# Sliding-window cache copy moved from a closing stage into the two feed-forward blocks

A Trainium2 kernel in raw Bass, reviewed for correctness before it was run.

## The reference

~~~python
import math
import jax, jax.numpy as jnp
from jax import lax
import numpy as np
D_MODEL = 1024
BATCH = 1
SEQ = 2048
DEPTH = 1
DEC_BATCH = 8
DEC_SEQ = 4
PAST_LEN = 2048
PAGE_SIZE = 128
HEAD_DIM = 64
ATT_WIDTH = D_MODEL // 2
ATT_HEADS = ATT_WIDTH // HEAD_DIM
SSM_WIDTH = D_MODEL - ATT_WIDTH
SSM_CH = 16
SSM_GROUPS = SSM_WIDTH // SSM_CH
SSM_STATE = 64
DILATIONS = ((128, 1), (512, 4), (2048, 16))
MAX_SPAN = max(w for w, _ in DILATIONS)
Q_BLOCK = 128
FFN_HIDDEN = -(-8 * D_MODEL // (3 * 256)) * 256
N_MOD = 6
EPS = 1e-6
kernel_name = 'hymba_s5_longnet_decode_step'
def rms_norm(x, gain):
    xf = x.astype(jnp.float32)
    return xf * lax.rsqrt(jnp.mean(xf * xf, axis=-1, keepdims=True) + EPS) * gain.astype(jnp.float32)
def ada_modulation(c, w_ada, b_ada):
    mod = jax.nn.silu(c.astype(jnp.float32)) @ w_ada.astype(jnp.float32) + b_ada.astype(jnp.float32)
    return jnp.split(mod[:, None, :], N_MOD, axis=-1)
def combine_dilations(outs, lses):
    w = jax.nn.softmax(jnp.stack(lses, axis=0), axis=0)
    return jnp.einsum('pbth,pbthd->bthd', w, jnp.stack(outs, axis=0))
def dilated_band_attention(q, k, v, dil, n_back):
    b, s, h, dh = q.shape
    n = s // dil
    n_pad = -(-n // Q_BLOCK) * Q_BLOCK
    nb = n_pad // Q_BLOCK
    z = b * dil
    def to_sub(a):
        a = a.reshape(b, n, dil, h, dh).transpose(0, 2, 1, 3, 4).reshape(z, n, h, dh)
        return jnp.pad(a, ((0, 0), (0, n_pad - n), (0, 0), (0, 0)))
    qs, ks, vs = to_sub(q), to_sub(k), to_sub(v)
    front = ((0, 0), (Q_BLOCK, 0), (0, 0), (0, 0))
    def blocks_with_prev(a):
        a = jnp.pad(a, front)
        prev = a[:, :n_pad].reshape(z, nb, Q_BLOCK, h, dh)
        cur = a[:, Q_BLOCK:].reshape(z, nb, Q_BLOCK, h, dh)
        return jnp.concatenate([prev, cur], axis=2)
    kb, vb = blocks_with_prev(ks), blocks_with_prev(vs)
    qb = qs.reshape(z, nb, Q_BLOCK, h, dh)
    scores = jnp.einsum('znqhd,znkhd->znhqk', qb, kb) * (HEAD_DIM ** -0.5)
    qi = jnp.arange(Q_BLOCK)[:, None]
    ki = jnp.arange(2 * Q_BLOCK)[None, :]
    dist = qi + Q_BLOCK - ki
    blk = jnp.arange(nb)[:, None, None]
    valid = (dist >= 0) & (dist <= n_back) & (blk * Q_BLOCK - Q_BLOCK + ki >= 0)
    scores = jnp.where(valid[None, :, None], scores, -jnp.inf)
    lse = jax.nn.logsumexp(scores, axis=-1)
    p = jnp.exp(scores - lse[..., None])
    o = jnp.einsum('znhqk,znkhd->znqhd', p, vb).reshape(z, n_pad, h, dh)[:, :n]
    lse = lse.transpose(0, 1, 3, 2).reshape(z, n_pad, h)[:, :n]
    o = o.reshape(b, dil, n, h, dh).transpose(0, 2, 1, 3, 4).reshape(b, s, h, dh)
    lse = lse.reshape(b, dil, n, h).transpose(0, 2, 1, 3).reshape(b, s, h)
    return o, lse
def dilated_gather_attention(q, k_all, v_all, n_past):
    t = q.shape[1]
    outs, lses = [], []
    for window, dil in DILATIONS:
        n_back = window // dil
        idx = n_past + jnp.arange(t)[:, None] - dil * jnp.arange(n_back + 1)[None, :]
        valid = idx >= 0
        idx = jnp.maximum(idx, 0)
        kg, vg = k_all[:, idx], v_all[:, idx]
        scores = jnp.einsum('bthd,btmhd->bthm', q, kg) * (HEAD_DIM ** -0.5)
        scores = jnp.where(valid[None, :, None, :], scores, -jnp.inf)
        lse = jax.nn.logsumexp(scores, axis=-1)
        p = jnp.exp(scores - lse[..., None])
        outs.append(jnp.einsum('bthm,btmhd->bthd', p, vg))
        lses.append(lse)
    return combine_dilations(outs, lses)
def attend_prompt(q, k, v):
    outs, lses = [], []
    for window, dil in DILATIONS:
        o, l = dilated_band_attention(q, k, v, dil, window // dil)
        outs.append(o)
        lses.append(l)
    keep = min(MAX_SPAN, q.shape[1])
    return combine_dilations(outs, lses), k[:, -keep:], v[:, -keep:]
def make_sample_attend(cache_k, cache_v):
    def attend(q, k, v):
        n_past, t = cache_k.shape[1], q.shape[1]
        k_all = jnp.concatenate([cache_k.astype(jnp.float32), k], axis=1)
        v_all = jnp.concatenate([cache_v.astype(jnp.float32), v], axis=1)
        o = dilated_gather_attention(q, k_all, v_all, n_past)
        return o, k_all[:, t:], v_all[:, t:]
    return attend
def _linear_combine(left, right):
    a_l, b_l = left
    a_r, b_r = right
    return a_r * a_l, a_r * b_l + b_r
def s5_mixer(u, h0, a_re, a_im, log_dt, b_re, b_im, c_re, c_im, d_skip, w_glu):
    f32 = jnp.float32
    bsz, t, _ = u.shape
    u = u.astype(f32)
    a = lax.complex(a_re.astype(f32), a_im.astype(f32))
    dt = jnp.exp(log_dt.astype(f32))[:, None]
    a_bar = jnp.exp(dt * a)
    b_bar = ((a_bar - 1.0) / a)[..., None] * lax.complex(b_re.astype(f32), b_im.astype(f32))
    c_mat = lax.complex(c_re.astype(f32), c_im.astype(f32))
    ug = u.reshape(bsz, t, SSM_GROUPS, SSM_CH).astype(jnp.complex64)
    bu = jnp.einsum('btgc,gnc->btgn', ug, b_bar)
    if h0 is not None:
        bu = bu.at[:, 0].add(a_bar * h0)
    a_seq = jnp.broadcast_to(a_bar, bu.shape)
    _, h = lax.associative_scan(_linear_combine, (a_seq, bu), axis=1)
    y = jnp.einsum('gcn,btgn->btgc', c_mat, h).real.reshape(bsz, t, SSM_WIDTH) + d_skip.astype(f32) * u
    y = jax.nn.gelu(y)
    y = y * jax.nn.sigmoid(y @ w_glu.astype(f32))
    return y, h[:, -1]
def decoder_layer(x, c, attend, h0, norm1_g, norm2_g, w_ada, b_ada, w_in, q_gain, k_gain,
                  ssm_a_re, ssm_a_im, ssm_log_dt, ssm_b_re, ssm_b_im, ssm_c_re, ssm_c_im, ssm_d, w_glu,
                  attn_out_g, ssm_out_g, w_out, w_gate, w_up, w_down):
    f32 = jnp.float32
    bsz, t, _ = x.shape
    shift1, scale1, gate1, shift2, scale2, gate2 = ada_modulation(c, w_ada, b_ada)
    h = rms_norm(x, norm1_g) * (1.0 + scale1) + shift1
    zcols = h @ w_in.astype(f32)
    q = zcols[..., :ATT_WIDTH].reshape(bsz, t, ATT_HEADS, HEAD_DIM)
    k = zcols[..., ATT_WIDTH:2 * ATT_WIDTH].reshape(bsz, t, ATT_HEADS, HEAD_DIM)
    v = zcols[..., 2 * ATT_WIDTH:3 * ATT_WIDTH].reshape(bsz, t, ATT_HEADS, HEAD_DIM)
    u = zcols[..., 3 * ATT_WIDTH:]
    q = rms_norm(q, q_gain)
    k = rms_norm(k, k_gain)
    o_att, k_keep, v_keep = attend(q, k, v)
    y_ssm, h_last = s5_mixer(u, h0, ssm_a_re, ssm_a_im, ssm_log_dt, ssm_b_re, ssm_b_im,
                             ssm_c_re, ssm_c_im, ssm_d, w_glu)
    merged = jnp.concatenate([rms_norm(o_att.reshape(bsz, t, ATT_WIDTH), attn_out_g),
                              rms_norm(y_ssm, ssm_out_g)], axis=-1)
    x1 = x.astype(f32) + gate1 * (merged @ w_out.astype(f32))
    h2 = rms_norm(x1, norm2_g) * (1.0 + scale2) + shift2
    ff = (jax.nn.silu(h2 @ w_gate.astype(f32)) * (h2 @ w_up.astype(f32))) @ w_down.astype(f32)
    y = x1 + gate2 * ff
    return y.astype(x.dtype), k_keep, v_keep, h_last
def setup_inputs(seed: int = 0) -> dict:
    key = jax.random.key(seed)
    ks = jax.random.split(key, 32)
    f32 = jnp.float32
    L = DEPTH
    n_buf = min(MAX_SPAN, PAST_LEN)
    def nrm(k, shape, scale):
        return jax.random.normal(k, shape, f32) * scale
    n_idx = jnp.arange(SSM_STATE, dtype=f32)
    return {
        'x_prompt': nrm(ks[0], (BATCH, SEQ, D_MODEL), 1.0),
        'x_sample': nrm(ks[1], (DEC_BATCH, DEC_SEQ, D_MODEL), 1.0),
        'cache_k': nrm(ks[2], (L, DEC_BATCH, n_buf, ATT_HEADS, HEAD_DIM), 1.0),
        'cache_v': nrm(ks[3], (L, DEC_BATCH, n_buf, ATT_HEADS, HEAD_DIM), 1.0),
        'state_ssm_re': nrm(ks[4], (L, DEC_BATCH, SSM_GROUPS, SSM_STATE), 0.3),
        'state_ssm_im': nrm(ks[5], (L, DEC_BATCH, SSM_GROUPS, SSM_STATE), 0.3),
        'c_prompt': nrm(ks[6], (BATCH, D_MODEL), 1.0),
        'c_sample': nrm(ks[7], (DEC_BATCH, D_MODEL), 1.0),
        'norm1_g': 1.0 + nrm(ks[8], (L, D_MODEL), 0.02),
        'norm2_g': 1.0 + nrm(ks[9], (L, D_MODEL), 0.02),
        'w_ada': nrm(ks[10], (L, D_MODEL, N_MOD * D_MODEL), 0.5 * D_MODEL ** -0.5),
        'b_ada': nrm(ks[11], (L, N_MOD * D_MODEL), 0.02),
        'w_in': nrm(ks[12], (L, D_MODEL, 3 * ATT_WIDTH + SSM_WIDTH), D_MODEL ** -0.5),
        'q_gain': 1.0 + nrm(ks[13], (L, HEAD_DIM), 0.02),
        'k_gain': 1.0 + nrm(ks[14], (L, HEAD_DIM), 0.02),
        'ssm_a_re': -0.5 + nrm(ks[15], (L, SSM_GROUPS, SSM_STATE), 0.01),
        'ssm_a_im': math.pi * n_idx + nrm(ks[16], (L, SSM_GROUPS, SSM_STATE), 0.01),
        'ssm_log_dt': jax.random.uniform(ks[17], (L, SSM_GROUPS), f32, math.log(1e-3), math.log(1e-1)),
        'ssm_b_re': nrm(ks[18], (L, SSM_GROUPS, SSM_STATE, SSM_CH), (2 * SSM_CH) ** -0.5),
        'ssm_b_im': nrm(ks[19], (L, SSM_GROUPS, SSM_STATE, SSM_CH), (2 * SSM_CH) ** -0.5),
        'ssm_c_re': nrm(ks[20], (L, SSM_GROUPS, SSM_CH, SSM_STATE), (2 * SSM_STATE) ** -0.5),
        'ssm_c_im': nrm(ks[21], (L, SSM_GROUPS, SSM_CH, SSM_STATE), (2 * SSM_STATE) ** -0.5),
        'ssm_d': nrm(ks[22], (L, SSM_WIDTH), 1.0),
        'w_glu': nrm(ks[23], (L, SSM_WIDTH, SSM_WIDTH), SSM_WIDTH ** -0.5),
        'attn_out_g': 1.0 + nrm(ks[24], (L, ATT_WIDTH), 0.02),
        'ssm_out_g': 1.0 + nrm(ks[25], (L, SSM_WIDTH), 0.02),
        'w_out': nrm(ks[26], (L, D_MODEL, D_MODEL), D_MODEL ** -0.5),
        'w_gate': nrm(ks[27], (L, D_MODEL, FFN_HIDDEN), D_MODEL ** -0.5),
        'w_up': nrm(ks[28], (L, D_MODEL, FFN_HIDDEN), D_MODEL ** -0.5),
        'w_down': nrm(ks[29], (L, FFN_HIDDEN, D_MODEL), FFN_HIDDEN ** -0.5),
    }
def reference(x_prompt, x_sample, cache_k, cache_v, state_ssm_re, state_ssm_im, c_prompt, c_sample,
              norm1_g, norm2_g, w_ada, b_ada, w_in, q_gain, k_gain,
              ssm_a_re, ssm_a_im, ssm_log_dt, ssm_b_re, ssm_b_im, ssm_c_re, ssm_c_im, ssm_d, w_glu,
              attn_out_g, ssm_out_g, w_out, w_gate, w_up, w_down):
    f32 = jnp.float32
    xp, xs = x_prompt, x_sample
    kp_l, vp_l, hp_l, ks_l, vs_l, hs_l = [], [], [], [], [], []
    for layer in range(DEPTH):
        w = tuple(p[layer] for p in (norm1_g, norm2_g, w_ada, b_ada, w_in, q_gain, k_gain,
                                     ssm_a_re, ssm_a_im, ssm_log_dt, ssm_b_re, ssm_b_im, ssm_c_re, ssm_c_im,
                                     ssm_d, w_glu, attn_out_g, ssm_out_g, w_out, w_gate, w_up, w_down))
        xp, kp, vp, hp = decoder_layer(xp, c_prompt, attend_prompt, None, *w)
        h0 = lax.complex(state_ssm_re[layer].astype(f32), state_ssm_im[layer].astype(f32))
        xs, ks_, vs_, hs = decoder_layer(xs, c_sample, make_sample_attend(cache_k[layer], cache_v[layer]), h0, *w)
        kp_l.append(kp); vp_l.append(vp); hp_l.append(hp)
        ks_l.append(ks_); vs_l.append(vs_); hs_l.append(hs)
    hp_all = jnp.stack(hp_l, axis=0)
    hs_all = jnp.stack(hs_l, axis=0)
    return (xp, xs, jnp.stack(kp_l, axis=0), jnp.stack(vp_l, axis=0), hp_all.real, hp_all.imag,
            jnp.stack(ks_l, axis=0), jnp.stack(vs_l, axis=0), hs_all.real, hs_all.imag)
_drawn_inputs = setup_inputs
def setup_inputs(seed=0):
    import zlib
    import numpy as np
    out = dict(_drawn_inputs(seed))
    spreads = {}
    factors = {'norm1_g': 3.086,
     'norm2_g': 8.0,
     'q_gain': 8.0,
     'k_gain': 2.928,
     'ssm_a_re': 3.662,
     'attn_out_g': 8.0,
     'ssm_out_g': 8.0}
    for name, (base, spread) in spreads.items():
        noise = np.random.default_rng([zlib.crc32(name.encode()), seed]).standard_normal(out[name].shape)
        drawn = base * np.exp(spread * noise) if base else spread * noise
        out[name] = __import__('jax').numpy.asarray(drawn.astype(out[name].dtype))
    for name, factor in factors.items():
        out[name] = (out[name] * factor).astype(out[name].dtype)
    return out
~~~

## The kernel before

This version passed the check below.

Parts that the change does not touch are left out, as marked.

~~~python
import concourse.bass as bass
from concourse import mybir
from contextlib import ExitStack
import math
F32 = mybir.dt.float32
ALU = mybir.AluOpType
ACT = mybir.ActivationFunctionType
AX = mybir.AxisListType
D = 1024
SEQ = 2048
NB, TS = 8, 4
NS = NB * TS
ROWS = SEQ + NS
HEADS, HD = 8, 64
AW = HEADS * HD
SW = D - AW
GROUPS, CH, ST = 32, 16, 64
PAST = 2048
FF = 2816
NMOD = 6
EPS = 1e-6
KT = D // 128
# ... lines 23 to 33 left out
class Pool_:
# ... lines 35 to 37 left out
    def sb(self, name, shape, dt=F32):
        return self.ctx.enter_context(self.nc.sbuf_tensor(name + self.suffix, shape, dt))
    def ps(self, name, shape):
        return self.ctx.enter_context(self.nc.psum_tensor(name + self.suffix, shape, F32))
    def sem(self, name):
        handle = self.ctx.enter_context(self.nc.semaphore(name + self.suffix))
        self.nums.append(handle.num)
        return handle
    def clear(self):
# ... lines 47 to 52 left out
        if runs:
            with self.nc.Block() as block:
                @block.gpsimd
                def _(pool):
                    for a, b in runs:
# ... lines 58 to 73 left out
def run_steps(eng, step, sections, mult):
    for first, end, looped in sections:
        if looped:
            with eng.Fori(0, (end - first) // mult) as i:
                for j in range(mult):
                    step(Turn(first + j, i, mult))
# ... lines 80 to 100 left out
def modulation_stage(nc, t, const, w_in_sb, s_win):
    NC = 1 + NB
    CW = 512
    CHUNKS = NMOD * D // CW
    TURNS = CHUNKS // 2
    with ExitStack() as ctx:
        P = Pool_(nc, ctx)
# ... lines 108 to 116 left out
        s_w, s_mm, s_add, s_st = (P.sem2(x) for x in ("m_w", "m_mm", "m_add", "m_st"))
        block = ctx.enter_context(nc.Block())
        w_v = t["w_ada"].rearrange("(k p) n -> p k n", p=128)
        b_v = t["b_ada"].rearrange("(o n) -> o n", o=1)
        @block.sync
        def _(sp):
            sp.dma_start(c_sb[0:1, :], t["c_prompt"]).then_inc(s_c, 16)
            sp.dma_start(c_sb[1:NC, :], t["c_sample"]).then_inc(s_c, 16)
            with sp.Fori(0, TURNS) as i:
                for p in range(2):
                    sp.wait_ge(s_mm[p], i)
# ... lines 128 to 135 left out
        def _(act):
            act.wait_ge(s_c, 32)
            act.activation(c_act[:, :], c_sb[:, :], ACT.Silu).then_inc(s_silu, 1)
            with act.Fori(0, TURNS) as i:
                for p in range(2):
                    act.wait_ge(s_add[p], i + 1)
# ... lines 142 to 145 left out
        def _(pe):
# ... lines 147 to 150 left out
            pe.wait_ge(s_cT, 1)
            with pe.Fori(0, TURNS) as i:
                for p in range(2):
                    pe.wait_ge(s_w[p], i * 32 + 32)
# ... lines 155 to 159 left out
        def _(dve):
            dve.wait_ge(s_cTp, 1)
            dve.tensor_copy(cT[:, :, :], cT_ps[:, 0:KT * NC].rearrange("p (k n) -> p k n", n=NC)).then_inc(s_cT, 1)
            with dve.Fori(0, TURNS) as i:
                for p in range(2):
                    dve.wait_ge(s_mm[p], i + 1)
# ... lines 166 to 174 left out
def projection_stage(nc, t, const, w_in_sb, s_win):
    TILES = SEQ // 128 + 1
    SECTIONS = ((0, TILES - 3, True), (TILES - 3, TILES, False))
    with ExitStack() as ctx:
        P = Pool_(nc, ctx)
        A = P.sb("p_scale", [128, 2, D])
        B = P.sb("p_shift", [128, 2, D])
# ... lines 182 to 197 left out
        S = {n: P.sem2("p_" + n) for n in names}
        s_act, s_dve = P.sem("p_act"), P.sem("p_dve")
        block = ctx.enter_context(nc.Block())
        @block.sync
        def _(sp):
            sp.dma_start(x[:, 0], t["x_prompt"][0:128, :]).then_inc(S["x"][0], 16)
# ... lines 204 to 212 left out
            def step(n):
                r, p, i = rows_of(n), n.slot(2), n.times(1, 2)
                if n.i is not None or n.add + 2 < TILES:
                    load = n + 2
                    sp.wait_ge(S["h"][p], i + 1)
                    sp.dma_start(x[0:rows_of(load), p], t["x_sample"] if is_sample(load) else
                                 t["x_prompt"][tile_rows(load), :]).then_inc(S["x"][p], 16)
                new = is_sample(n)
                rows = slice(0, NS) if new else tile_rows(n)
                sp.wait_ge(S["qkg"][p], i + 1)
                sp.dma_start(t["q"][tile_rows(n), :], qk[0:r, p, 0:AW]).then_inc(S["qks"][p], 16)
                sp.dma_start(t["k_new" if new else "k_prompt"][rows, :], qk[0:r, p, AW:2 * AW]).then_inc(S["qks"][p], 16)
                sp.wait_ge(S["ve"][p], i + 1)
                sp.dma_start(t["v_new" if new else "v_prompt"][rows, :], vu[0:r, p, 0:AW]).then_inc(S["vus"][p], 16)
                sp.wait_ge(S["ue"][p], i + 1)
                sp.dma_start(t["u"][tile_rows(n), :], vu[0:r, p, AW:D]).then_inc(S["vus"][p], 16)
# ... lines 229 to 282 left out
        def _(dve):
# ... lines 284 to 312 left out
            lookahead(dve, ahead, behind, TILES, SECTIONS)
        @block.gpsimd
        def _(pool):
            pool.wait_ge(s_g, 16 * 7)
# ... lines 317 to 323 left out
DILATIONS = ((2048, 16), (512, 4), (128, 1))
QB = 128
assert all(w // d == QB for w, d in DILATIONS)
NEG = -1e30
OROW = AW + 2 * HEADS
def attention_stage(nc, t, const):
    BLOCKS = SEQ // QB
    STEPS = BLOCKS * len(DILATIONS)
    SCALE = HD ** -0.5
    SECTIONS = ((0, 4, False), (4, 16, True), (16, 20, False), (20, 32, True), (32, 36, False),
                (36, 44, True), (44, 48, False))
    LOADS = ((0, 4, False), (4, 16, True), (16, 32, True), (32, 48, True))
# ... lines 336 to 352 left out
    with ExitStack() as ctx:
        P = Pool_(nc, ctx)
# ... lines 355 to 372 left out
        (qT_ps, kT_ps, qT_sb, kT_sb, scored, masked, negmax, exped, pT_ps, pT_dve, pT_act, pv_done, o_sb) = (
            P.sem("a_" + x) for x in ("qTp", "kTp", "qTs", "kTs", "sc", "mk", "nm", "ex", "pTp", "pTd", "pTa", "pv", "ob"))
        block = ctx.enter_context(nc.Block())
        @block.gpsimd
        def _(pool):
            pool.memset(mask[:, :], 0.0).then_inc(mask_made, 1)
# ... lines 379 to 387 left out
            for p in range(2):
                pool.wait_ge(o_stored[p], 16 * STEPS // 2)
        @block.sync
        def _(sp):
            def step(n):
# ... lines 393 to 544 left out
LC = 8
GB = 8
BLKS = GROUPS // GB
NCH = SEQ // LC
HALF = NCH // 128
Z_W, Z_M, Z_C, Z_CJ, Z_T = 0, 2 * GB * 128, 3 * GB * 128, 4 * GB * 128, 5 * GB * 128
Z_COLS = Z_T + 2 * GB * NCH
TWO_PI_HI = 6.28125
TWO_PI_LO = 2 * math.pi - TWO_PI_HI
ROUND = 1.5 * 2.0 ** 23
def bc(ap, shape):
    return ap.broadcast_to(shape)
def state_space_constants_stage(nc, t, const, keep):
    with ExitStack() as ctx:
        P = Pool_(nc, ctx)
# ... lines 560 to 598 left out
        z = t["zc"]
        block = ctx.enter_context(nc.Block())
        @block.sync
        def _(sp):
            for j, name in enumerate(("ssm_a_re", "ssm_a_re", "ssm_a_im", "ssm_a_im")):
# ... lines 604 to 627 left out
        def _(act):
# ... lines 629 to 635 left out
            act.activation(sm[:, SINH, :], sm[:, R, :], ACT.Sin, scale=0.5).then_inc(s_sin, 1)
            with act.Fori(0, BLKS) as i:
                act.wait_ge(d_zw, i * 16)
                for a in range(2):
# ... lines 640 to 642 left out
        def _(pe):
# ... lines 644 to 654 left out
            mm.then_inc(s_cT, 1)
            with pe.Fori(0, BLKS) as i:
                pe.wait_ge(s_wT_out, i * 2)
                for a, w in enumerate((wA, wJ)):
# ... lines 659 to 673 left out
                mm.then_inc(s_mp, 1)
        @block.gpsimd
        def _(pool):
            pool.wait_ge(s_small, 1)
            with pool.Fori(0, BLKS) as i:
                st = Steps(pool, s_pool, i * POOL_STEPS)
                pool.wait_ge(d_zt, i * 16)
# ... lines 681 to 709 left out
        def _(dve):
# ... lines 711 to 781 left out
            base = st.n
            with dve.Fori(0, BLKS) as i:
                st = Steps(dve, s_dve, i * DVE_STEPS + base)
                g0 = bass.ds(i * GB, GB)
# ... lines 786 to 819 left out
POOL_STEPS = 2 + 8 + 7 * 3
DVE_STEPS = 5
def state_space_stage(nc, t, const, keep):
    with ExitStack() as ctx:
        P = Pool_(nc, ctx)
# ... lines 825 to 834 left out
        G = P.sb("y_G", [128, 2, NCH])
        H = P.sb("y_H", [128, 2, 2, NCH + 1])
# ... lines 837 to 851 left out
        (d_u, d_h, d_y, d_f, zeroed, uTp, uTa, uTd, uSs, v_ps, gmul, gsum, scanned, turned, yp, ya, s_blk, finp, fino,
         h0s, hsp, hso, s_dve, s_pe_hs, grouped) = (P.sem("y_" + x) for x in (
             "du", "dh", "dy", "df", "zero", "uTp", "uTa", "uTd", "uSs", "vp", "gm", "gs", "sc", "tu", "yp", "ya", "blk", "fp", "fo",
             "h0s", "hsp", "hso", "dve", "peh", "gr"))
        block = ctx.enter_context(nc.Block())
        up = t["u"][0:SEQ, :].rearrange("(h k s) c -> k h s c", h=HALF, s=LC)
        us = t["u"][SEQ:ROWS, :].rearrange("(b s) c -> b s c", s=TS)
        yp_d = t["y"][0:SEQ, :].rearrange("(h k s) c -> k h s c", h=HALF, s=LC)
        ys_d = t["y"][SEQ:ROWS, :].rearrange("(b s) c -> b s c", s=TS)
        SECTIONS = ((0, BLKS, True),)
        @block.sync
        def _(sp):
            def constants_in(n):
# ... lines 865 to 879 left out
            run_steps(sp, step, ((2, BLKS, True),), 2)
        @block.gpsimd
        def _(pool):
            pool.memset(uSg[:, :, 0:TS, :], 0.0)
# ... lines 884 to 937 left out
        def _(pe):
            pe.wait_ge(zeroed, 1)
            def step(n):
                Z = zc[:, n.slot(2)]
# ... lines 942 to 1039 left out
RUN_STEPS = 5 + GB
def sample_attention_stage(nc, t, const):
    TILES = 9
    NEW = 3 * TS
    COLS = TILES * 128 + NEW
    BANKS = ((0, 512), (512, 1024), (1024, COLS))
    R = TS * HEADS
    PAIRS = AW // 128
    GT = TILES + 1
    SCALE = HD ** -0.5
    SECTIONS = ((0, NB - 2, True), (NB - 2, NB, False))
    with ExitStack() as ctx:
        P = Pool_(nc, ctx)
# ... lines 1053 to 1072 left out
        ps_f = P.ps("b_ps_f", [128, 512])
        d_k, d_v = P.sem2("b_dk"), P.sem2("b_dv")
        (made, s_sel, kTp, kTa, kTd, qm, scored, masked, s_top, shift, exped, pTp, pTs, pvp, rd, omd, fp, fo, d_o) = (P.sem("b_" + x) for x in (
            "made", "s_sel", "kTp", "kTa", "kTd", "qm", "scored", "masked", "top_s", "shift", "exped", "pTp", "pTs", "pvp", "rd", "omd", "fp", "fo", "do"))
        block = ctx.enter_context(nc.Block())
        @block.sync
        def _(sp):
            def step(n):
                p = n.slot(2)
                for name, new, dst, dstn, sem in (("cache_k", "k_new", kt, kn, d_k), ("cache_v", "v_new", vt, vn, d_v)):
                    if sem is d_k:
                        wait(sp, kTp, n.times(GT) - GT)
                    else:
                        wait(sp, pvp, n.times(1) - 1)
                    seq = t[name][bass.ds(n.idx, 1)].squeeze(0)
                    sp.dma_start(dst[:, p, 0:TS, :], seq.rearrange("(n d) c -> n d c", d=16)[:, 0:TS, :]).then_inc(sem[p], 16)
                    sp.dma_start(dst[:, p, TS:2 * TS, :], seq[PAST - 512:, :].rearrange("(n d) c -> n d c", d=4)).then_inc(sem[p], 16)
                    sp.dma_start(dst[:, p, 2 * TS, :], seq[PAST - 128:, :]).then_inc(sem[p], 16)
                    for j in range(3):
                        sp.dma_start(dstn[j * TS:(j + 1) * TS, p, :], t[new][bass.ds(n.times(TS), TS), :]).then_inc(sem[p], 16)
                    if sem is d_k:
                        for j in range(TS):
                            sp.dma_start(q[j * HEADS:(j + 1) * HEADS, p, :],
# ... lines 1096 to 1098 left out
            run_steps(sp, step, ((2, NB, True),), 2)
        @block.gpsimd
        def _(pool):
            pool.memset(mask[:, :], 0.0).then_inc(made, 1)
            pool.wait_ge(made, 1)
            wide = mask[:, 0:2 * TS * 128].rearrange("p (a r k) -> p a r k", a=2, r=TS)
            last = mask[:, 2 * TS * 128:TILES * 128]
            new = mask[:, TILES * 128:].rearrange("p (a k) -> p a k", a=3)
            def select(view, pattern, base, mult):
                pool.affine_select(out=view, in_=view, compare_op=ALU.is_ge, fill=NEG, base=base, pattern=pattern,
                                   channel_multiplier=mult).then_inc(made, 1)
            select(wide, [[0, 2], [HEADS, TS], [0, 128]], HEADS - 1, -1)
            select(last, [[HEADS, 128]], HEADS - 1, -1)
            select(new, [[0, 3], [-HEADS, TS]], 0, 1)
            pool.wait_ge(made, 4)
            select(wide, [[0, 2], [-HEADS, TS], [0, 128]], 0, 1)
            select(new[:, 1:3, :], [[0, 2], [HEADS, TS]], HEADS - 1, -1)
        @block.tensor
        def _(pe):
            ident = const["ident"]
            def transposes(n):
                p = n.slot(2)
                pe.wait_ge(d_k[p], n.times(160, 2) + 160)
                for g in range(GT):
                    wait(pe, (kTa, kTd)[g % 2], n.times(GT // 2) + g // 2)
# ... lines 1124 to 1187 left out
        def _(dve):
# ... lines 1189 to 1196 left out
            def keys_out(n):
                p = n.slot(2)
                dve.wait_ge(d_k[p], n.times(160, 2) + 160)
                wait(dve, kTp, n.times(GT))
                dve.tensor_tensor(qd[:, :].rearrange("p (h d) -> p h d", h=HEADS), q[:, p].rearrange("p (h d) -> p h d", h=HEADS),
# ... lines 1202 to 1235 left out
def mix_stage(nc, t, const):
    TILES = SEQ // 128 + 1
    SECTIONS = ((0, 1, False), (1, TILES - 4, True), (TILES - 4, TILES, False))
    KS = SW // 128
    NP = len(DILATIONS)
    with ExitStack() as ctx:
        P = Pool_(nc, ctx)
# ... lines 1243 to 1274 left out
        (ready, yTp, yTs, gap, expd, merged, oasq, glu, sig, ymd, roots, recips, md, mTp, mTa, mTd, wo, x1d, x1sq, r2, h2d, hTp, hTa, hTd,
         s_dve, s_mul, s_rec, s_fold) = (P.sem("c_" + v) for v in ("ready", "yTp", "yTs", "gap", "expd", "merged", "oasq", "glu_s", "sig", "ymd", "roots",
             "recips", "md", "mTp", "mTa", "mTd", "wo", "x1d", "x1sq", "r2", "h2d", "hTp", "hTa", "hTd", "s_dve", "s_mul", "s_rec", "s_fold"))
        block = ctx.enter_context(nc.Block())
        def wait_store(eng, n):
            p = n.slot(2)
            wait(eng, d_h[1 - p], n.times(16, 2) + (16 if p else 0))
        def exists(n):
            return n.i is not None or 0 <= n.add < TILES
        @block.sync
        def _(sp):
            def load_a(n):
# ... lines 1287 to 1322 left out
            for p in range(2):
                sp.wait_ge(d_1[p], 16 * ((TILES + 1 - p) // 2))
        @block.gpsimd
        def _(pool):
            def store_h(n):
# ... lines 1328 to 1476 left out
                    dve.wait_ge(expd, n.times(1) + 1)
                    st.link(dve.tensor_tensor(wd[:, :, :], wt[:, :, :], ot[:, p, :, AW + HEADS:], ALU.mult))
                    st.link(dve.tensor_tensor(big[:, :], wd[:, 0], wd[:, 1], ALU.add))
                    st.link(dve.tensor_tensor(big[:, :], big[:, :], wd[:, 2], ALU.add))
                    st.link(dve.reciprocal(big[:, :], big[:, :]))
                    st.link(dve.tensor_tensor(wt[:, :, :], wt[:, :, :], bc(big[:, :].unsqueeze(1), [128, NP, HEADS]), ALU.mult))
                    part = [ot[:, p, a, 0:AW].rearrange("p (h d) -> p h d", h=HEADS) for a in range(NP)]
                    for a in range(NP):
                        st.did(dve.tensor_tensor(part[a], part[a], bc(wt[:, a, :].unsqueeze(2), [128, HEADS, HD]), ALU.mult))
                    st.wait()
                    st.link(dve.tensor_tensor(o3, part[0], part[1], ALU.add))
                    dve.tensor_tensor(o3, o3, part[2], ALU.add).then_inc(merged, 1)
                    assert st.n == FOLD
                dve.wait_ge(sig, n.times(1) + 1)
                dve.tensor_tensor(ym[0:r, :], y[0:r, p], sg[0:r, :], ALU.mult).then_inc(ymd, 1)
                dve.wait_ge(roots, n.times(1) + 1)
                dve.reciprocal(ss[0:r, 2, :], ss[0:r, 1, :]).then_inc(recips, 1)
            def halves(n):
                r = rows_of(n)
                dve.wait_ge(hTp, n.times(1) + 1)
                wait_store(dve, n)
                dve.tensor_copy(h2T[:, 4:8, 0:r], ps_h[:, 512:].rearrange("p (k n) -> p k n", n=128)[:, :, 0:r]).then_inc(hTd, 1)
            def mT_out(n):
                r = rows_of(n)
                wait(dve, wo, n.times(1))
                dve.wait_ge(mTp, n.times(1) + 1)
                dve.tensor_copy(mT[:, 4:8, 0:r], ps_mT[:, 512:].rearrange("p (k n) -> p k n", n=128)[:, :, 0:r]).then_inc(mTd, 1)
            def step(n):
                r, p, j = rows_of(n), n.slot(2), 1 if is_sample(n) else 0
                last = n.i is None and n.add == TILES - 1
                if not last:
                    ahead(n + 1)
                dve.wait_ge(wo, n.times(1) + 1)
                wait(dve, d_1[p], n.times(16, 2))
                dve.tensor_tensor(x1[0:r, p], ps_w[0:r, :], gate1[0:r, j], ALU.mult).then_inc(s_mul, 1)
                dve.wait_ge(d_x[p], n.times(16, 2) + 16)
                dve.wait_ge(s_mul, n.times(1) + 1)
                dve.tensor_tensor(x1[0:r, p], x1[0:r, p], x[0:r, p], ALU.add).then_inc(x1d, 1)
                if n.i is not None or n.add > 0:
                    halves(n + -1)
                if not last:
                    mT_out(n + 1)
                dve.wait_ge(r2, n.times(1) + 1)
                dve.reciprocal(s2[0:r, 2:3], s2[0:r, 1:2]).then_inc(s_rec, 1)
                dve.wait_ge(s_rec, n.times(1) + 1)
                wait(dve, hTp, n.times(1))
                dve.scalar_tensor_tensor(h2[0:r, :], x1[0:r, p], s2[0:r, 2:3], A2[0:r, j], ALU.mult, ALU.mult).then_inc(s_dve, 1)
            ahead(Turn(0))
            mT_out(Turn(0))
            run_steps(dve, step, SECTIONS, 2)
            halves(Turn(TILES - 1))
FOLD = 11
def ffn_block(nc, t, const, a, e, cuts):
    HC = FF // 128
    W = e - a
    FULL = W // 128
    TILES = [(j, 128) for j in range(FULL)] + ([(FULL, NS)] if W % 128 else [])
    TURNED = [TILES[g:g + 4] for g in range(0, len(TILES), 4)]
    C, G = len(cuts), len(TURNED)
    DOWN = ((0, 2, False), (2, KT - 2, True), (KT - 2, KT, False))
    with ExitStack() as ctx:
        P = Pool_(nc, ctx, f"_{a}")
        h2T = P.sb("f_h2T", [128, KT, W])
        aT = P.sb("f_aT", [128, HC, W])
        w = P.sb("f_w", [128, 2, 2, KT, 128])
        wd = P.sb("f_wd", [128, 2, HC, 128])
        gate2 = P.sb("f_gate2", [128, 2, D])
        sl = P.sb("f_sl", [128, 2, 512])
        dT = P.sb("f_dT", [128, W])
        xb = P.sb("f_x1", [128, 2, len(TILES), 128])
        yb = P.sb("f_y", [128, 2, len(TILES), 128])
        ps = [[P.ps(f"f_ps{p}{x}", [128, 512]) for x in range(C)] for p in range(2)]
        ps_t = [P.ps(f"f_ps_t{x}", [128, 512]) for x in range(2)]
        d_h, d_g = P.sem("f_dh"), P.sem("f_dg")
        d_w, d_wd, d_x, d_y = P.sem2("f_dw"), P.sem2("f_dwd"), P.sem2("f_dx"), P.sem2("f_dy")
        gated, upped, silued, hidden, down, down_out, turned, scaled, y_done = (
            P.sem("f_" + v) for v in ("gated", "upped", "silued", "hidden", "down", "down_out", "turned", "scaled", "y_done"))
        block = ctx.enter_context(nc.Block())
        XN = 16 * (2 if len(TILES) > FULL else 1)
        def piece(arr, p, arr_t, cols):
            yield arr[:, p, 0:FULL], arr_t[0].rearrange("(j p) n -> p j n", p=128)[:, :, cols]
            if len(TILES) > FULL:
                yield arr[0:NS, p, FULL], arr_t[1][:, cols]
        @block.sync
        def _(sp):
            sp.dma_start(h2T[:, :, :], t["h2T"][:, :, a:e]).then_inc(d_h, 16)
            def load_w(n):
                p = n.slot(2)
                wait(sp, upped, n.times(C) - C)
                cols = bass.ds(n.times(128), 128)
                for j, name in enumerate(("w_gate", "w_up")):
                    sp.dma_start(w[:, p, j], t[name].rearrange("(k p) n -> p k n", p=128)[:, :, cols]).then_inc(d_w[p], 16)
            def load_d(n):
                p = n.slot(2)
                cols = bass.ds(n.times(128), 128)
                wait(sp, down, n.times(C) - C)
                sp.dma_start(wd[:, p], t["w_down"].rearrange("(k p) n -> p k n", p=128)[:, :, cols]).then_inc(d_wd[p], 16)
                wait(sp, y_done, n.times(1) - 1)
                for dst, src in piece(xb, p, (t["x1"][a:a + FULL * 128, :], t["x1"][a + FULL * 128:e, :]), cols):
                    sp.dma_start(dst, src).then_inc(d_x[p], 16)
            load_w(Turn(0))
            load_w(Turn(1))
            for j in range(2):
                load_modulation(sp, t, gate2[0:(128, NS)[j], j], 5, d_g, j == 1)
            load_d(Turn(0))
            load_d(Turn(1))
            run_steps(sp, load_w, ((2, HC, True),), 2)
            run_steps(sp, load_d, ((2, KT, True),), 2)
        @block.tensor
        def _(pe):
            pe.wait_ge(d_h, 16)
            def up(n):
                p = n.slot(2)
                pe.wait_ge(d_w[p], n.times(32, 2) + 32)
                for c, (c0, c1) in enumerate(cuts):
                    wait(pe, hidden, n.times(C) - C + c + 1)
                    for j, sem in enumerate((gated, upped)):
                        for k in range(KT):
                            mm = pe.matmul(ps[j][c][:, 0:c1 - c0], w[:, p, j, k, :], h2T[:, k, c0:c1], start=(k == 0), stop=(k == KT - 1))
                        mm.then_inc(sem, 1)
            def product(n):
                p = n.slot(2)
                pe.wait_ge(d_wd[p], n.times(16, 2) + 16)
                for c, (c0, c1) in enumerate(cuts):
                    wait(pe, down_out, n.times(C) - 2 * C + c + 1)
                    for k in range(HC):
                        mm = pe.matmul(ps[p][c][:, 0:c1 - c0], wd[:, p, k, :], aT[:, k, c0:c1], start=(k == 0), stop=(k == HC - 1))
                    mm.then_inc(down, 1)
            def turn_back(n):
                pe.wait_ge(down_out, n.times(C) + C)
                for g, tiles in enumerate(TURNED):
                    before = g - 1 if g > 1 else max(x for x in range(G) if x % 2 == g) + 1 - G
                    wait(pe, scaled, n.times(G) + before)
                    for j, r in tiles:
                        mm = pe.transpose(ps_t[g % 2][0:r, (j % 4) * 128:(j % 4 + 1) * 128], dT[:, j * 128:j * 128 + r], const["ident"][:, :])
                    mm.then_inc(turned, 1)
            run_steps(pe, up, ((0, 2, False), (2, HC, True)), 2)
            pe.wait_ge(hidden, HC * C)
            product(Turn(0))
            def step(n):
                if n.i is not None or n.add < KT - 1:
                    product(n + 1)
                turn_back(n)
            run_steps(pe, step, DOWN, 2)
        @block.scalar
        def _(act):
            def silu(n):
                for c, (c0, c1) in enumerate(cuts):
                    q = (n.add * C + c) % 2
                    act.wait_ge(gated, n.times(C) + c + 1)
                    wait(act, hidden, n.times(C) + c - 1)
                    act.activation(sl[:, q, 0:c1 - c0], ps[0][c][:, 0:c1 - c0], ACT.Silu).then_inc(silued, 1)
            def out(n):
                for c, (c0, c1) in enumerate(cuts):
                    act.wait_ge(down, n.times(C) + c + 1)
                    wait(act, turned, n.times(G))
                    act.activation(dT[:, c0:c1], ps[n.slot(2)][c][:, 0:c1 - c0], ACT.Copy).then_inc(down_out, 1)
            def store(n):
                p = n.slot(2)
                act.wait_ge(y_done, n.times(1) + 1)
                for src, dst in piece(yb, p, (t["y_prompt"][a:a + FULL * 128, :], t["y_sample"]), bass.ds(n.times(128), 128)):
                    act.dma_start(dst, src).then_inc(d_y[p], 16)
            run_steps(act, silu, ((0, 2, False), (2, HC, True)), 2)
            out(Turn(0))
            def step(n):
                if n.i is not None or n.add < KT - 1:
                    out(n + 1)
                store(n)
            run_steps(act, step, DOWN, 2)
            for p in range(2):
                act.wait_ge(d_y[p], XN * KT // 2)
        @block.vector
        def _(dve):
            def hide(n):
                for c, (c0, c1) in enumerate(cuts):
                    q = (n.add * C + c) % 2
                    dve.wait_ge(silued, n.times(C) + c + 1)
                    dve.wait_ge(upped, n.times(C) + c + 1)
                    dve.tensor_tensor(aT[:, hidden_row(n), c0:c1].rearrange("p o n -> p (o n)"), sl[:, q, 0:c1 - c0], ps[1][c][:, 0:c1 - c0], ALU.mult).then_inc(hidden, 1)
            def hidden_row(n):
                return bass.ds(n.idx, 1)
            def residual(n):
                p = n.slot(2)
                cols = bass.ds(n.times(128), 128)
                wait(dve, d_y[p], n.times(XN, 2))
                for g, tiles in enumerate(TURNED):
                    dve.wait_ge(turned, n.times(G) + g + 1)
                    j0, m = tiles[0][0], sum(r == 128 for _, r in tiles)
                    if m:
                        last = dve.tensor_tensor(yb[:, p, j0:j0 + m, :], ps_t[g % 2][:, 0:m * 128].rearrange("p (j n) -> p j n", n=128),
                                                 bc(gate2[:, 0, cols].unsqueeze(1), [128, m, 128]), ALU.mult)
                    if m < len(tiles):
                        last = dve.tensor_tensor(yb[0:NS, p, j0 + m, :], ps_t[g % 2][0:NS, m * 128:(m + 1) * 128], gate2[0:NS, 1, cols], ALU.mult)
                    last.then_inc(scaled, 1)
                dve.wait_ge(d_x[p], n.times(XN, 2) + XN)
                dve.wait_ge(scaled, n.times(G) + G)
                if len(TILES) > FULL:
                    dve.tensor_tensor(yb[0:NS, p, FULL], yb[0:NS, p, FULL], xb[0:NS, p, FULL], ALU.add)
                dve.tensor_tensor(yb[:, p, 0:FULL], yb[:, p, 0:FULL], xb[:, p, 0:FULL], ALU.add).then_inc(y_done, 1)
            run_steps(dve, hide, ((0, HC, True),), 2)
            dve.wait_ge(d_g, 32)
            run_steps(dve, residual, ((0, KT, True),), 2)
def ffn_stage(nc, t, const):
    ffn_block(nc, t, const, 0, 1024, ((0, 512), (512, 1024)))
    ffn_block(nc, t, const, 1024, ROWS, ((0, 352), (352, 704), (704, 1056)))
def constants(nc, P):
    ident = P.sb("ident", [128, 128])
    eps = P.sb("eps", [128, 1])
    sgn = P.sb("sgn", [128, 1])
    nsgn = P.sb("nsgn", [128, 1])
    turn = P.sb("turn", [128, 128])
    s_ident = P.sem("s_ident")
    block_ctx = nc.Block()
    with block_ctx as block:
        @block.gpsimd
        def _(pool):
            pool.memset(ident[:, :], 0.0).then_inc(s_ident, 1)
            pool.wait_ge(s_ident, 1)
            pool.affine_select(out=ident[:, :], in_=ident[:, :], compare_op=ALU.not_equal, fill=1.0,
                               base=0, pattern=[[-1, 128]], channel_multiplier=1).then_inc(s_ident, 1)
            pool.memset(eps[:, :], EPS).then_inc(s_ident, 1)
            pool.memset(sgn[:, :], 1.0)
            pool.memset(nsgn[:, :], -1.0)
            pool.memset(turn[:, :], 0.0).then_inc(s_ident, 1)
            pool.wait_ge(s_ident, 4)
            for v, below in ((sgn, -1.0), (nsgn, 1.0)):
                pool.affine_select(out=v[:, :], in_=v[:, :], compare_op=ALU.is_ge, fill=below, base=ST - 1,
                                   pattern=[[0, 1]], channel_multiplier=-1)
            for fill, base in ((-1.0, -ST), (1.0, ST)):
                pool.affine_select(out=turn[:, :], in_=turn[:, :], compare_op=ALU.not_equal, fill=fill,
                                   base=base, pattern=[[-1, 128]], channel_multiplier=1).then_inc(s_ident, 1)
                pool.wait_ge(s_ident, 5 + (base > 0))
    return {"ident": ident, "eps": eps, "sgn": sgn, "nsgn": nsgn, "turn": turn}
def build(nc, t, stages=("proj", "ssm", "att", "satt", "mix", "ffn", "cache")):
    for name, shape in (("mod", [1 + NB, NMOD * D]), ("q", [ROWS, AW]), ("k_new", [NS, AW]), ("v_new", [NS, AW]),
                        ("u", [ROWS, SW]), ("y", [ROWS, SW]), ("zc", [BLKS, 128, Z_COLS]), ("o", [len(DILATIONS), SEQ, OROW]),
                        ("att_new", [NS, AW]), ("x1", [ROWS, D]), ("h2T", [128, KT, ROWS])):
        if name not in t:
            t[name] = nc.dram_tensor("scratch_" + name, shape, F32, kind="Internal").ap()
    with ExitStack() as ctx:
        P = Pool_(nc, ctx)
        const = constants(nc, P)
        with ExitStack() as c2:
            P2 = Pool_(nc, c2)
            w_in_sb = P2.sb("w_in_sb", [128, KT, 2 * D])
            s_win = P.sem("s_win")
            if "proj" in stages:
                modulation_stage(nc, t, const, w_in_sb, s_win)
                projection_stage(nc, t, const, w_in_sb, s_win)
        if "ssm" in stages:
            keep = {"pw": P.sb("keep_pw", [128, 2, GROUPS, LC + 1]), "rho8": P.sb("keep_rho8", [128, GROUPS]),
                    "e8": P.sb("keep_e8", [128, 2, GROUPS]), **const}
            state_space_constants_stage(nc, t, const, keep)
            state_space_stage(nc, t, const, keep)
        if "att" in stages:
            attention_stage(nc, t, const)
        if "satt" in stages:
            sample_attention_stage(nc, t, const)
        if "mix" in stages:
            mix_stage(nc, t, const)
        if "ffn" in stages:
            ffn_stage(nc, t, const)
        if "cache" in stages:
            cache_stage(nc, t, const)
def cache_stage(nc, t, const):
    with ExitStack() as ctx:
        P = Pool_(nc, ctx)
        d_k = P.sem("w_d")
        block = ctx.enter_context(nc.Block())
        @block.sync
        def _(sp):
            for cache, new, out in (("cache_k", "k_new", "k_sample"), ("cache_v", "v_new", "v_sample")):
                for b in range(NB):
                    sp.dma_start(t[out][b, 0:PAST - TS, :], t[cache][b, TS:PAST, :]).then_inc(d_k, 16)
                    sp.dma_start(t[out][b, PAST - TS:PAST, :], t[new][b * TS:(b + 1) * TS, :]).then_inc(d_k, 16)
            sp.wait_ge(d_k, 16 * 4 * NB)
INS = ('x_prompt', 'x_sample', 'cache_k', 'cache_v', 'state_ssm_re', 'state_ssm_im', 'c_prompt', 'c_sample',
       'norm1_g', 'norm2_g', 'w_ada', 'b_ada', 'w_in', 'q_gain', 'k_gain', 'ssm_a_re', 'ssm_a_im', 'ssm_log_dt',
       'ssm_b_re', 'ssm_b_im', 'ssm_c_re', 'ssm_c_im', 'ssm_d', 'w_glu', 'attn_out_g', 'ssm_out_g', 'w_out',
       'w_gate', 'w_up', 'w_down')
OUTS = (('y_prompt', (SEQ, D), (1, SEQ, D)), ('y_sample', (NS, D), (NB, TS, D)),
        ('k_prompt', (SEQ, AW), (1, 1, SEQ, HEADS, HD)), ('v_prompt', (SEQ, AW), (1, 1, SEQ, HEADS, HD)),
        ('ssm_re_prompt', (GROUPS, ST), (1, 1, GROUPS, ST)), ('ssm_im_prompt', (GROUPS, ST), (1, 1, GROUPS, ST)),
        ('k_sample', (NB, PAST, AW), (1, NB, PAST, HEADS, HD)), ('v_sample', (NB, PAST, AW), (1, NB, PAST, HEADS, HD)),
        ('ssm_re_sample', (NB, GROUPS, ST), (1, NB, GROUPS, ST)), ('ssm_im_sample', (NB, GROUPS, ST), (1, NB, GROUPS, ST)))
FLAT = {'x_prompt': (SEQ, D), 'x_sample': (NS, D), 'cache_k': (NB, PAST, AW), 'cache_v': (NB, PAST, AW),
        'c_prompt': (1, D), 'c_sample': (NB, D)}
def kernel(**inputs):
    import numpy as _np
    import concourse.bacc as _bacc
    from concourse import mybir as _mybir
    from concourse.bass_utils import run_bass_kernel_spmd as _run
    nc = _bacc.Bacc("TRN2", target_bir_lowering=False, num_devices=1)
    arrays, t = {}, {}
    for name in INS:
        a = _np.asarray(inputs[name])
        a = _np.ascontiguousarray(a.reshape(FLAT[name] if name in FLAT else a.shape[1:]))
        arrays[f"in_{name}_dram"] = a
        t[name] = nc.dram_tensor(f"in_{name}_dram", a.shape, _mybir.dt.from_np(a.dtype), kind="ExternalInput").ap()
    for i, (name, shape, _) in enumerate(OUTS):
        t[name] = nc.dram_tensor(f"out_{i}_dram", shape, F32, kind="ExternalOutput").ap()
    build(nc, t)
    r = _run(nc, [arrays], core_ids=[0])
    return tuple(r.results[0][f"out_{i}_dram"].reshape(shape) for i, (_, _, shape) in enumerate(OUTS))
~~~

## The change

The shifted key and value caches (`k_sample`, `v_sample`) are DRAM-to-DRAM copies that used to run alone in a last stage. The change issues them from the GpSimd queue, which the feed-forward blocks leave idle, so that they move while the tensor engine multiplies. The first block carries the key cache and the second the value cache. Each batch's copy is released by the progress counter `hidden`, so the copies spread over the gate/up phase instead of competing with the weight loads all at once.

~~~diff
--- before.py
+++ after.py
@@ -1525,9 +1525,9 @@
             mT_out(Turn(0))
             run_steps(dve, step, SECTIONS, 2)
             halves(Turn(TILES - 1))
 FOLD = 11
-def ffn_block(nc, t, const, a, e, cuts):
+def ffn_block(nc, t, const, a, e, cuts, window):
     HC = FF // 128
     W = e - a
     FULL = W // 128
     TILES = [(j, 128) for j in range(FULL)] + ([(FULL, NS)] if W % 128 else [])
@@ -1550,8 +1550,9 @@
         d_h, d_g = P.sem("f_dh"), P.sem("f_dg")
         d_w, d_wd, d_x, d_y = P.sem2("f_dw"), P.sem2("f_dwd"), P.sem2("f_dx"), P.sem2("f_dy")
         gated, upped, silued, hidden, down, down_out, turned, scaled, y_done = (
             P.sem("f_" + v) for v in ("gated", "upped", "silued", "hidden", "down", "down_out", "turned", "scaled", "y_done"))
+        d_m = P.sem("f_dm")
         block = ctx.enter_context(nc.Block())
         XN = 16 * (2 if len(TILES) > FULL else 1)
         def piece(arr, p, arr_t, cols):
             yield arr[:, p, 0:FULL], arr_t[0].rearrange("(j p) n -> p j n", p=128)[:, :, cols]
@@ -1581,8 +1582,16 @@
             load_d(Turn(0))
             load_d(Turn(1))
             run_steps(sp, load_w, ((2, HC, True),), 2)
             run_steps(sp, load_d, ((2, KT, True),), 2)
+        @block.gpsimd
+        def _(pool):
+            cache, new, out = (t[x] for x in window)
+            for b in range(NB):
+                pool.wait_ge(hidden, (2 * b + 1) * C)
+                pool.dma_start(out[b, 0:PAST - TS, :], cache[b, TS:PAST, :]).then_inc(d_m, 16)
+                pool.dma_start(out[b, PAST - TS:PAST, :], new[b * TS:(b + 1) * TS, :]).then_inc(d_m, 16)
+            pool.wait_ge(d_m, 32 * NB)
         @block.tensor
         def _(pe):
             pe.wait_ge(d_h, 16)
             def up(n):
@@ -1676,10 +1685,10 @@
             run_steps(dve, hide, ((0, HC, True),), 2)
             dve.wait_ge(d_g, 32)
             run_steps(dve, residual, ((0, KT, True),), 2)
 def ffn_stage(nc, t, const):
-    ffn_block(nc, t, const, 0, 1024, ((0, 512), (512, 1024)))
-    ffn_block(nc, t, const, 1024, ROWS, ((0, 352), (352, 704), (704, 1056)))
+    ffn_block(nc, t, const, 0, 1024, ((0, 512), (512, 1024)), ("cache_k", "k_new", "k_sample"))
+    ffn_block(nc, t, const, 1024, ROWS, ((0, 352), (352, 704), (704, 1056)), ("cache_v", "v_new", "v_sample"))
 def constants(nc, P):
     ident = P.sb("ident", [128, 128])
     eps = P.sb("eps", [128, 1])
     sgn = P.sb("sgn", [128, 1])
@@ -1706,9 +1715,9 @@
                 pool.affine_select(out=turn[:, :], in_=turn[:, :], compare_op=ALU.not_equal, fill=fill,
                                    base=base, pattern=[[-1, 128]], channel_multiplier=1).then_inc(s_ident, 1)
                 pool.wait_ge(s_ident, 5 + (base > 0))
     return {"ident": ident, "eps": eps, "sgn": sgn, "nsgn": nsgn, "turn": turn}
-def build(nc, t, stages=("proj", "ssm", "att", "satt", "mix", "ffn", "cache")):
+def build(nc, t, stages=("proj", "ssm", "att", "satt", "mix", "ffn")):
     for name, shape in (("mod", [1 + NB, NMOD * D]), ("q", [ROWS, AW]), ("k_new", [NS, AW]), ("v_new", [NS, AW]),
                         ("u", [ROWS, SW]), ("y", [ROWS, SW]), ("zc", [BLKS, 128, Z_COLS]), ("o", [len(DILATIONS), SEQ, OROW]),
                         ("att_new", [NS, AW]), ("x1", [ROWS, D]), ("h2T", [128, KT, ROWS])):
         if name not in t:
@@ -1735,22 +1744,8 @@
         if "mix" in stages:
             mix_stage(nc, t, const)
         if "ffn" in stages:
             ffn_stage(nc, t, const)
-        if "cache" in stages:
-            cache_stage(nc, t, const)
-def cache_stage(nc, t, const):
-    with ExitStack() as ctx:
-        P = Pool_(nc, ctx)
-        d_k = P.sem("w_d")
-        block = ctx.enter_context(nc.Block())
-        @block.sync
-        def _(sp):
-            for cache, new, out in (("cache_k", "k_new", "k_sample"), ("cache_v", "v_new", "v_sample")):
-                for b in range(NB):
-                    sp.dma_start(t[out][b, 0:PAST - TS, :], t[cache][b, TS:PAST, :]).then_inc(d_k, 16)
-                    sp.dma_start(t[out][b, PAST - TS:PAST, :], t[new][b * TS:(b + 1) * TS, :]).then_inc(d_k, 16)
-            sp.wait_ge(d_k, 16 * 4 * NB)
 INS = ('x_prompt', 'x_sample', 'cache_k', 'cache_v', 'state_ssm_re', 'state_ssm_im', 'c_prompt', 'c_sample',
        'norm1_g', 'norm2_g', 'w_ada', 'b_ada', 'w_in', 'q_gain', 'k_gain', 'ssm_a_re', 'ssm_a_im', 'ssm_log_dt',
        'ssm_b_re', 'ssm_b_im', 'ssm_c_re', 'ssm_c_im', 'ssm_d', 'w_glu', 'attn_out_g', 'ssm_out_g', 'w_out',
        'w_gate', 'w_up', 'w_down')
~~~

## The check

The check is the build for the chip, then a run in the instruction-level simulator with its race detector on. The run must end, and the outputs must be finite and agree with the reference within bounds. The ways it can end:

A. it passes
B. a data race: two accesses to the same memory (SBUF, PSUM or DRAM) that nothing orders, a PSUM bank conflict among them
C. a semaphore race: a wait that different increments can meet, or an increment or clear that is not ordered with a wait and can change what the wait sees
D. deadlock or hang: instructions wait on each other for ever, whether the build finds the cycle, the simulator stops, or the run times out
E. NaN or inf turns up in an output or on the way
F. wrong values: finite, but they differ from the reference by more than the check allows
G. a read of memory that was never written or still holds another tile's data, or an access out of bounds
H. the build refuses the kernel: no space, an operand or instruction that the hardware rules do not allow, or a check of the builder such as low-precision accumulation
I. the chip stops the program with an error

## The review, before the run

**Pacing waits.** The new queue waits on `pool.wait_ge(hidden, (2 * b + 1) * C)`. Only VectorE raises `hidden`, once per cut in `hide`, and `run_steps(dve, hide, ((0, HC, True),), 2)` runs 11 trips of two turns. That is 22·C increments: 44 in the first block (C = 2) and 66 in the second (C = 3). The highest wait is at b = 7, 15·C: 30 and 45. Every wait is reachable.

Nothing waits on GpSimd inside the block, so the extra waits cannot close a cycle. The increments come from one engine in order, so each threshold has a single meaning. TensorE and ScalarE already wait on the same counter.

**Completion count.** Each batch issues two copies at 16 each, so 8 · 2 · 16 = 256. The closing `pool.wait_ge(d_m, 32 * NB)` asks for 256. Several copies share `d_m`, but no intermediate value is ever waited on. The DMA Engines page of the Trainium skill warns of partial counts when in-flight transfers share a semaphore; here only the full total is used, which proves every transfer landed.

**Clear and reuse of semaphores.** `d_m` is made with `P.sem`, which records its number for the pool's clear. The queue drains all 256 before the block ends, so no increment can arrive after the clear. The suffix `f"_{a}"` keeps the two blocks' names apart. One more semaphore on top of 19 in this stage is fewer than `mix_stage` holds.

**DRAM ordering.** `k_new` and `v_new` are written in `projection_stage` and already read by `sample_attention_stage`, several blocks earlier. No feed-forward queue touches these tensors, the caches or the two outputs. The block writes only `y_prompt` and `y_sample`. The first block writes `k_sample` and the second `v_sample`, so the two blocks share no destination.

**Indices.** `out[b, 0:PAST - TS, :]` takes `cache[b, TS:PAST, :]`, 2044 rows on both sides. `out[b, PAST - TS:PAST, :]` takes `new[b * TS:(b + 1) * TS, :]`, 4 rows. Together they cover all 2048 rows once, without overlap. These are the removed stage's slices. The window tuples name existing keys, and the local `out` in the GpSimd function does not collide with ScalarE's `def out(n)`, which lives in another function.

**Issuing engine.** This deserves the least trust: a 4 MiB copy goes from an SP queue to the software descriptor path. Both sides are float32, with no cast and no transpose, so the queue may carry it.

If each 2 KiB row is one descriptor, there are 2044. 2044 = 4·7·73; even over only 14 engines that is about 146 descriptors per engine. A 16 KiB ring share of 16-byte descriptors holds about 1024. Merging contiguous rows would only lower the count.

Pacing also limits the backlog. Two turns of gate/up work in the first block are 2·2·2·8 = 64 float32 matmuls of 512 columns, tens of microseconds, and a 4 MiB copy takes a time of that order. Even a backlog would only delay the queue.

**Port sharing.** VectorE can lock GpSimd out of the shared SBUF port and delay descriptor writing. The SBUF page calls this a stall for the length of an instruction. It costs time and no ordering depends on it.

**Space.** No SBUF or PSUM tensor is added. The second block's tensors stay near 200,600 bytes per partition plus about 3.7 KB of constants, as in the passing version.

**Coverage and numerics.** `build` no longer runs a cache stage, but both outputs are written inside `ffn_stage`, which is in the default stages. The copies are bit-exact and the arithmetic of the block is unchanged. No uninitialised read appears.

Chances: A 90%, B 2%, C 2%, D 2%, E 0.5%, F 1%, G 0.5%, H 1.5%, I 0.5%.

Forecast: A.

## The result

The version passed the check.

## Which parts matter

Each of these was run through the same check:

- the change without its part at lines 1585 to 1585 (from `@block.tensor`) of the kernel before: produced NaN or inf ("output 0 (1, 2048, 1024): relative error 6.766e-06 (under 2e-2 is asked for); farthest at (0, 2035, 240): -55.9720344543457 for -55.976036071777344 / output 1 (8, 4, 1024): relative error 4.264e-06 (under 2e-2 is asked for); farthest at (2, 3, 439): -31.413076400756836 for -31.412343978881836 / output 2 (1, 1, 2048, 8, 64): relative error 5.835e-07 (under 2e-2 is asked for); farthest at (0, 0, 1306, 4, 24): -8.48544979095459 for -8.485509872436523")
- the change without its part at lines 1739 to 1752 (from `if "cache" in stages:`) of the kernel before: passed the check

## Why

The move holds because the copies depend on data finished long before, write rows that no one else touches, and are drained before the block ends.

**The copies must exist somewhere.** Once `"cache"` is gone from the default `stages`, the GpSimd function in `ffn_block` is the only place that writes `k_sample` and `v_sample`. The run without that function decides this point: it ended in NaN or inf. Outputs 0, 1 and 2 of that run are printed with relative errors of 6.766e-06, 4.264e-06 and 5.835e-07, so the feed-forward result does not depend on the new queue.

The printed text stops after output 2 and does not name the bad output. By `OUTS`, the two caches are outputs 6 and 7. DRAM that was never written holds NaN in the simulator, so these two are the natural source, by inference.

**Pacing waits.** `pool.wait_ge(hidden, (2 * b + 1) * C)` asks at most 15·C, at b = 7: 30 in the first block and 45 in the second. `hide` raises `hidden` C times per turn over 22 turns, so it reaches 44 and 66. A factor of 4 in place of 2 would ask 25·C at b = 6, which never comes, and the queue would hang (not run).

No data rides on this wait. The sources are complete before the block, so a wrong but reachable threshold would only change the timing.

**Draining.** Sixteen copies at 16 each bring `d_m` to 256, and `pool.wait_ge(d_m, 32 * NB)` asks exactly 256. Because only the total is awaited, copies in flight together on one semaphore cannot meet the wait early. Waiting for 16 per batch after issuing both of its copies would have let one copy's increments stand in for the other's. This was not run.

**DRAM order.** `k_new` and `v_new` are stored in `projection_stage` and read in `sample_attention_stage`, both in blocks before the feed-forward stage. Apart from the new GpSimd function, nothing shown in `ffn_block` writes them, the caches or the two outputs. The first block fills `k_sample` and the second `v_sample`, each under its own window tuple. Passing the same tuple twice would write one output twice and leave the other unwritten (not run).

**Rows.** `out[b, 0:PAST - TS, :]` is rows 0 to 2043 and `out[b, PAST - TS:PAST, :]` is rows 2044 to 2047. The two copies of a batch run unordered, which is safe only because these ranges are disjoint.

**Space and operands.** Only a semaphore is added. The copies are float32 on both sides with no transpose, so they need nothing the GpSimd queue lacks; the build and the simulator accepted them.

**What is not settled.** The run that kept lines 1739 to 1752 passed, but the default `stages` no longer lists `"cache"`, so that code was never called. It shows that the leftover was inert. It does not show what happens if both paths write the outputs. No timing is printed, so any gain from the overlap is unproven. The bodies of `Pool_.clear` and of some of `projection_stage` are left out above; the race detector's pass covers them rather than a reading of the lines.

## On a chip

The simulator pass leaves open how the software descriptor rings take copies of 2044 rows issued from GpSimd: the Trainium skill's page Debugging Trainium Hangs lists too many descriptors for the SBUF carveout on the Pool queue as a cause of hangs. Its SBUF page adds that a VectorE instruction in a 2-port perf mode locks GpSimd out while descriptors are to be written, which would cost time; the VectorE instructions of this block are all `tensor_tensor`, which by that page has no such mode. No chip run is shown for either.

## The review in hindsight

The forecast was right. The steps that decided it were the counts (15·C against 22·C, 256 against 256) and the line that "both outputs are written inside `ffn_stage`, which is in the default stages". The run without the GpSimd function showed that this last point carries the result, though the review gave it one sentence near the end.

One real flaw is in the paragraph marked as least trusted. "A 16 KiB ring share of 16-byte descriptors holds about 1024" takes a per-engine ring size that the skill pages do not give; they state only the carveout per partition and two groups of 16 partitions. The conclusion did not rest on it alone, and no run tests the ring on a chip.

## What to carry to other kernels

When work moves from a stage of its own onto an idle queue inside another stage, check first that every output still has a writer on the default path: leaving the new queue out here gave NaN or inf. Then compare the largest wait on a borrowed progress counter with that counter's final value in every instance of the block. Let a semaphore shared by several DMAs in flight together be awaited only at their full total, and drain it before it is cleared.
